# A change to a kernel

A Trainium2 kernel in raw Bass. Each change is traced through the code before it is run; then its result is given, and at the end why.

## The inputs

From the reference program:

~~~python
D_MODEL = 1024
BATCH = 1
SEQ = 128
DEPTH = 2
DEC_BATCH = 1
DEC_SEQ = 256
PAST_LEN = 128
GRID_W = 64
CHUNK = 128
Q_BLOCK = 128
SGU_GROUPS = 4
SGU_WIDTH = 256
MLA_HEADS = 4
MLA_Q_LORA = 256
MLA_KV_LORA = 128
MLA_NOPE = 64
MLA_ROPE = 32
MLA_V = 64
NA_HEADS = 4
NA_HEAD_DIM = 64
NA_WIN_ROWS = 8
NA_WIN_COLS = 16
DIFF_HEADS = 4
DIFF_QK_DIM = 64
DIFF_V_DIM = 2 * DIFF_QK_DIM
N_BRANCHES = 4
PEER_HEADS = 8
PEER_N_KEYS = 128
PEER_N_EXPERTS = PEER_N_KEYS * PEER_N_KEYS
PEER_KEY_DIM = 256
PEER_TOPK = 16
PEER_TOKEN_BLOCK = 128
ROPE_THETA = 10000.0
LN_EPS = 1e-6
NEG_BIG = -1e30
DEEPNORM_ALPHA = (2 * DEPTH) ** 0.25
DEEPNORM_BETA = (8 * DEPTH) ** -0.25
SPLITS = (SGU_WIDTH, SGU_WIDTH,
          MLA_Q_LORA, MLA_KV_LORA, MLA_ROPE,
          NA_HEADS * NA_HEAD_DIM, NA_HEADS * NA_HEAD_DIM, NA_HEADS * NA_HEAD_DIM,
          DIFF_HEADS * 2 * DIFF_QK_DIM, DIFF_HEADS * 2 * DIFF_QK_DIM, DIFF_HEADS * DIFF_V_DIM)
IN_WIDTH = sum(SPLITS)
~~~

The reference program's inputs, by name, type and shape:

~~~text
x_prompt: float32 [1, 128, 1024]
x_sample: float32 [1, 256, 1024]
cache_mla_ckv: float32 [1, 2, 128, 128]
cache_mla_krope: float32 [1, 2, 128, 32]
cache_na_k: float32 [1, 2, 128, 4, 64]
cache_na_v: float32 [1, 2, 128, 4, 64]
cache_diff_k: float32 [1, 2, 128, 4, 128]
cache_diff_v: float32 [1, 2, 128, 4, 128]
c: float32 [1, 1024]
c_ctx: float32 [1024]
w_mod: float32 [2, 1024, 6144]
b_mod: float32 [2, 6144]
w_in: float32 [2, 1024, 3232]
sgu_norm_g: float32 [2, 256]
sgu_w: float32 [2, 4, 128, 128]
sgu_b: float32 [2, 4, 128]
mla_q_norm_g: float32 [2, 256]
mla_w_uq: float32 [2, 256, 384]
mla_kv_norm_g: float32 [2, 128]
mla_w_ukv: float32 [2, 128, 512]
na_rpb: float32 [2, 4, 15, 31]
diff_lambda_q1: float32 [2, 64]
diff_lambda_k1: float32 [2, 64]
diff_lambda_q2: float32 [2, 64]
diff_lambda_k2: float32 [2, 64]
diff_norm_g: float32 [2, 128]
w_branch_a: float32 [2, 256, 1024]
w_branch_b: float32 [2, 256, 1024]
w_branch_c: float32 [2, 256, 1024]
w_branch_d: float32 [2, 512, 1024]
w_gate: float32 [2, 1024, 4096]
b_gate: float32 [2, 4096]
w_out: float32 [2, 1024, 1024]
ln1_g: float32 [2, 1024]
ln1_b: float32 [2, 1024]
peer_w_q: float32 [2, 1024, 2048]
peer_subkeys: float32 [2, 8, 2, 128, 128]
peer_u: float32 [2, 16384, 1024]
peer_v: float32 [2, 16384, 1024]
ln2_g: float32 [2, 1024]
ln2_b: float32 [2, 1024]
~~~

## The kernel

This version passes the check below. Parts that the changes do not touch are left out, as marked.

~~~python
from contextlib import ExitStack
import math
import numpy as np
import concourse.bass as bass
from concourse import mybir
F32 = mybir.dt.float32
I32 = mybir.dt.int32
U32 = mybir.dt.uint32
ALU = mybir.AluOpType
ACT = mybir.ActivationFunctionType
AX = mybir.AxisListType
P = 128
D = 1024
KD = D // P
DEPTH = 2
NT = 3
GRID_W = 64
EPS = 1e-6
ALPHA = (2 * DEPTH) ** 0.25
HEADS = 4
NOPE, ROPE, MV = 64, 32, 64
MQK = NOPE + ROPE
NA_D = 64
DQK, DV = 64, 128
PH, TOPK, NKEYS = 8, 16, 128
NEXP = NKEYS * NKEYS
KSEL = PH * TOPK
NEG_BIG = -1e30
LOWEST = -3.0e38
IN_W = 3232
AU, AV, CQ, CKV, KR, NQ, NK, NV, DQ, DK, DVO = 0, 256, 512, 768, 896, 928, 1184, 1440, 1696, 2208, 2720
C_CKV, C_KR, C_NK, C_NV, C_DK, C_DV, C_W = 0, 128, 160, 416, 672, 1184, 1696
OUT_A, OUT_B, OUT_C, OUT_D = 0, 256, 512, 768
# ... lines 34 to 36 left out
W_SLOT = 1024
W_RING = 6
TT_FIRST = [0, 3, 7, 11]
B_NQ, B_NK, B_DQ, B_DK, TT_BLOCKS = 3, 5, 7, 11, 15
TT_SRC = [[CQ, CQ + 128, CKV], [NQ, NQ + 128, NK, NK + 128],
          [DQ + 128 * i for i in range(4)], [DK + 128 * i for i in range(4)]]
TT_CACHE = {0: [(2, C_CKV)], 1: [(2, C_NK), (3, C_NK + 128)], 3: [(i, C_DK + 128 * i) for i in range(4)]}
BRANCH_K = [2, 2, 2, 4]
HEAD_LAG = 2
P_BUFS = 6
SMALL_UQ, SMALL_KV = 0, 1
S_UKV, S_SW = 0, 512
STAGES = [(0, (0,)), (0, (1, 2)), (1, (0,)), (1, (1, 2))]
LATENT, CONTEXT = (1, 3), (0, 2)
EXPERT_TILES = [(0, 0), (0, 1), (0, 2), (1, 0), (1, 1), (1, 2)]
TILE_NO = {lt: n for n, lt in enumerate(EXPERT_TILES)}
TILES = len(EXPERT_TILES)
ALL_EXPERTS = KSEL * TILES
SMALL = 8
TIGHT = (0, 3)
PAIR = 2
STEP_EXPERTS = [tuple(range(e, e + PAIR)) for e in range(0, ALL_EXPERTS, PAIR)]
ALL_STEPS = len(STEP_EXPERTS)
STEP_OF = {e: g for g, es in enumerate(STEP_EXPERTS) for e in es}
FIRST_STEP = [STEP_OF[KSEL * n] for n in range(TILES)] + [ALL_STEPS]
def done_at(tight, packed):
    out = []
    for g, es in enumerate(STEP_EXPERTS):
        n = es[0] // KSEL
        at = g + (tight if n in TIGHT else packed)
        out.append(max(at, out[-1] + (g == FIRST_STEP[n])) if out else at)
    return out
GELU_AT, WTS_AT, DIAG_AT, SUM_AT = done_at(1, 1), done_at(2, 1), done_at(3, 2), done_at(4, 2)
PLACES = SUM_AT[-1] + 1
def steps_at(when):
    out = [[] for _ in range(PLACES)]
    for p, g in enumerate(when):
        out[g].append(p)
    return out
GELU_IN, WTS_IN, DIAG_IN, SUM_IN = steps_at(GELU_AT), steps_at(WTS_AT), steps_at(DIAG_AT), steps_at(SUM_AT)
V_LAG = 6
U_SMALL, V_SMALL = 4, 7
RINGS = U_SMALL + V_SMALL
MORE = 5
PACKED = RINGS // 2 + MORE
MORE_AT = 13184
def row_slots():
    slot, use, before, uses, last = {}, {}, {}, {}, {}
    for n in range(TILES):
        for k in range(KSEL):
            e = KSEL * n + k
            if n in TIGHT:
                takes = [("u", e, k % U_SMALL, (k % U_SMALL,)), ("v", e, U_SMALL + k % V_SMALL, (U_SMALL + k % V_SMALL,))]
            else:
                c = 2 * ((k + RINGS // 2) % PACKED)
                takes = [("uv", e, RINGS + c // 2, (c, c + 1) if c < RINGS - 1 else (c + 1, c + 2))]
            for what, e, at, cells in takes:
                key = (what, e)
                slot[key] = at
                uses[at] = use[key] = uses.get(at, 0) + 1
                before[key] = [x for i, x in enumerate(last.get(c) for c in cells) if x and x not in [last.get(c) for c in cells[:i]]]
                for c in cells:
                    last[c] = key
    return slot, use, before
ROW_SLOT, ROW_USE, ROW_BEFORE = row_slots()
def rows_of_dot(e):
    return ("u" if e // KSEL in TIGHT else "uv", e)
def rows_of_sum(e):
    return ("v" if e // KSEL in TIGHT else "uv", e)
M_BANKS = 6
HEAD_GROUPS = 4
HG = PH // HEAD_GROUPS
TOPK_PIECES = 15
BEST_PIECE = 11
def spread(ap, axis, n):
    shape = list(ap.shape)
    shape[axis] = n
    return ap.broadcast_to(shape)
def heads_of(m):
    return [(i, kind, h) for kind in "BCD" for i in range(len(STAGES[m][1])) for h in range(HEADS)]
def head_step(m, w):
    heads = heads_of(m)
    scores = [("s", m, w, n) for n in range(2 if heads[w][1] == "D" else 1)] if w < len(heads) else []
    pt = [("pt", m, w - HEAD_LAG)] if 0 <= w - HEAD_LAG < len(heads) else []
    o = [("o", m, w - HEAD_LAG - 1)] if w > HEAD_LAG else []
    return scores, pt + o
def branch_items(m, b):
    ot = [("ot", m, b, k) for k in range(BRANCH_K[b])]
# ... lines 125 to 135 left out
def gates_first(m):
    return [("gate", m, 0, n) for n in range(4)]
def middle_order(m):
    heads = heads_of(m)
    per = len(heads) // 3
    for w in range(len(heads) + HEAD_LAG + 1):
# ... lines 142 to 144 left out
        if i == 0:
# ... lines 146 to 149 left out
            for n, x in enumerate(late):
                share[wait + n * (steps - wait) // len(late)].append(x)
        yield from scores
        yield from share[i]
        yield from rest
def mod_stage(l):
    return CONTEXT[l]
def modt(l, j):
    return ("modt", mod_stage(l), j, l)
def mod_by_vector(l, j):
    return l == 0 and j >= 4
def mod_items(l, parts):
    out, parts = [], list(parts)
    for n, j in enumerate(parts):
        if mod_by_vector(l, j):
            out += [("macc", mod_stage(l), j, k, l) for k in range(2)] + [modt(l, j)]
        else:
            out += [("mod", mod_stage(l), j, l)] + ([modt(l, parts[n - 1])] if n else [])
    return out if mod_by_vector(l, parts[-1]) else out + [modt(l, parts[-1])]
def stage_items(m):
    l, tiles = STAGES[m]
    T = len(tiles)
# ... lines 172 to 204 left out
    def proj(j):
        return [("proj", 1, j, i) for i in range(len(latent))]
# ... lines 207 to 221 left out
WORK = work()
PLACE = {x: n for n, x in enumerate(WORK)}
def cost(x):
    T = len(STAGES[x[1]][1])
    return {"mod": 7, "modt": 1, "macc": 6, "hT": 1, "proj": 7, "norms": 12 * T, "gate": 1.8 * T, "sgu": 1, "tt": 1,
            "mq": 2, "kv": 1, "mqt": 1, "mkt": 1, "s": 1.5, "pt": 1, "o": 1, "ot": 1, "br": 0.6 * T, "outs": 8, "gb": 1.5,
            "mix": 7, "ln1": 9, "h2T": 2, "h2": 1, "pq": 1.8 * T, "ps": 1, "topk": 12 / HEAD_GROUPS}.get(x[0], 0)
def deal(first, last, steps):
    total = sum(cost(x) for x in WORK[first:last])
    out, done, n = [], 0.0, first
    for i in range(len(steps)):
        while n < last and done < total * (i + 1) / len(steps):
            done += cost(WORK[n])
            n += 1
        out.append(n)
    return out
def schedule():
    at = [0] * PLACES
    begin = [PLACE[("begin", m)] for m in range(4)] + [len(WORK)]
    spare, start = 12, 4
    for m in CONTEXT:
        n0 = TILE_NO[(STAGES[m][0], 0)]
        lo = FIRST_STEP[n0]
        body = range(lo + (start if m else 0), FIRST_STEP[n0 + 1])
        first = begin[m + 1] if m else PLACE[("topk", m, 0, 1, 3)]
        for n in range(lo, body.start):
            at[n] = begin[m + 1]
        for n, place in zip(body, deal(first, PLACE[("topk", m + 1, 0, 0, 0)], body)):
            at[n] = place
        first, last = PLACE[("topk", m + 1, 0, 1, 2)], begin[min(m + 3, 4)]
        body = range(FIRST_STEP[n0 + 1], FIRST_STEP[n0 + (3 if m == 0 else 2)] - spare)
        for n, place in zip(body, deal(first, last, body)):
            at[n] = place
        for n in range(body.stop, min(FIRST_STEP[n0 + 3] + start, PLACES)):
            at[n] = last
    assert at == sorted(at)
    return at
def finish_items(n):
    return [("fsum", n)] + [("fg", n, q) for q in range(2)] + [("fin", n)] + [("fl", n, q) for q in range(4)]
FINISH_AT = {SUM_AT[FIRST_STEP[n + 1] - 1]: n for n in range(TILES)}
def program():
    at, g, out = schedule(), 0, []
    for place in range(len(WORK) + 1):
        while g < len(at) and at[g] <= place:
            out.append(("step", g))
            if g in FINISH_AT:
                out += finish_items(FINISH_AT[g])
            g += 1
        out += WORK[place:place + 1]
    return out
PROGRAM = program()
LATENT_SHARE = {"proj": (1, 1), "mix": (1, 1), "pq": (1, 1), "gate": (1, 1), "br": (1, 1), "ps": (1, 1), "h2": (1, 1),
                "s": (2, 3), "pt": (2, 3), "o": (2, 3), "ot": (2, 3), "tt": (2, 3), "kv": (2, 3), "mqt": (2, 3), "mkt": (2, 3)}
def vector_sums():
    at, out = schedule(), []
    for e in range(ALL_EXPERTS):
        k, place = e % KSEL, at[SUM_AT[STEP_OF[e]]]
        x = WORK[place] if place < len(WORK) else ("end", -1)
        n, of = LATENT_SHARE.get(x[0], (0, 1)) if x[1] in LATENT else (0, 1) if x[0] in ("topk", "norms", "ln1") else (1, 4)
        out.append(SMALL <= k and (k + 1) * n // of > k * n // of)
    return out
VECTOR_SUM = vector_sums()
def by_vector(e):
    return VECTOR_SUM[e]
SUM_NO, _sums = [], {True: 0, False: 0}
for _e in range(ALL_EXPERTS):
    SUM_NO.append(_sums[by_vector(_e)])
    _sums[by_vector(_e)] += 1
def sums_before(e, vector):
    return sum(by_vector(i) == vector for i in range(e))
XN_NO, _made = {}, 0
for _x in WORK:
    if _x[0] == "begin":
        for _i in range(len(STAGES[_x[1]][1])):
            _made += 1
            XN_NO["hT", _x[1], _i] = _made
    elif _x[0] == "ln1":
        _made += 1
        XN_NO["h2T", _x[1], _x[2]] = _made
EXPERT_WORK = ("step", "fsum", "fg", "fin", "fl")
FIXED_BY = {"proj": "a", "gate": "a", "sgu": "v", "mq": "v", "kv": "a", "mqt": "v", "mkt": "a", "pt": "a", "ot": "a",
            "gb": "a", "o": "v", "br": "v", "mix": "v", "fg": "a", "fl": "v"}
def evacuator(x):
    kind = x[0]
    if kind in ("hT", "h2T", "h2", "ps"):
        return "av"[x[3] % 2]
    if kind == "pq":
        return "av"[x[2] % 2]
    if kind in ("mod", "modt"):
        return "a" if x[3] else "v"
    if kind == "tt":
        return "v" if x[3] == 0 else "a"
    if kind == "s":
        i, what, h = heads_of(x[1])[x[2]]
        return "v" if what == "C" and x[1] in LATENT else "p"
    return FIXED_BY[kind]
NO_PSUM = ("begin", "macc", "norms", "outs", "ln1_rows", "ln1", "topk", "step", "fsum", "fin")
ITEMS = [x for x in PROGRAM if x[0] not in NO_PSUM]
INDEX = {x: n for n, x in enumerate(ITEMS)}
EVAC_BY = [evacuator(x) for x in ITEMS]
EVAC_COUNT = []
_seen = {"v": 0, "a": 0, "p": 0}
for _w in EVAC_BY:
    _seen[_w] += 1
    EVAC_COUNT.append(_seen[_w])
ROWS = [x[1:] for x in WORK if x[0] == "s"]
ROW_NO = {x: n for n, x in enumerate(ROWS)}
LOCAL = {x: n - ROW_NO[(x[0], 0, 0)] for n, x in enumerate(ROWS)}
D_HEADS = [x for x in ROWS if heads_of(x[0])[x[1]][1] == "D" and x[2] == 0]
C_HEADS = [x for x in ROWS if heads_of(x[0])[x[1]][1] == "C" and x[0] in LATENT]
SLOTS = []
# ... lines 333 to 352 left out
SLOT_OF = {s: n for n, s in enumerate(SLOTS)}
HEAD_SLOTS = W_RING + RINGS * D // W_SLOT
HEAD_LAST = max(n for n, s in enumerate(SLOTS) if s[1] == 0)
# ... lines 356 to 379 left out
        of = BRANCH_K[s[2]] // 2
# ... lines 381 to 386 left out
PACK = ([("mod", j, q) for j in range(12) for q in range(4)] + [("in", j, q) for j in range(7) for q in range(4)]
# ... lines 388 to 390 left out
PACK_OF = {s: n for n, s in enumerate(PACK)}
def slot_width(s):
    if s[0] == "small" and s[2] == SMALL_UQ:
        return 768
    if s[0] == "in":
        return 2 * min(512, IN_W - 512 * s[2])
    return W_SLOT
# ... lines 398 to 403 left out
        def take(n):
            at[0] += n
            return at[0] - n
        def region(o, n):
            assert o + n <= words
            return work[:, o:o + n]
# ... lines 410 to 412 left out
        self.proj = region(po, T * IN_W).rearrange("p (t n) -> p t n", t=T)
# ... lines 414 to 453 left out
        self.ln1 = region(po + D, 2 * D)
# ... lines 455 to 467 left out
M_WORDS = 25952
HEAD_BASE = 10560
def build(nc, a, outs):
    with ExitStack() as ctx:
        def sb(name, words, dt=F32):
            return ctx.enter_context(nc.sbuf_tensor(name, [P, words], dt))
        def sem(name):
            return ctx.enter_context(nc.semaphore(name))
# ... lines 476 to 490 left out
        acc = sb("acc", D)
        wdiag = sb("wdiag", SMALL * P)[:, :].rearrange("p (j n) -> p j n", j=SMALL)
        dots = sb("dots", SMALL)
        acts = sb("acts", SMALL)
        wts = sb("wts", SMALL)
        ring = sb("ring", RINGS * D)
        psum = ctx.enter_context(nc.psum_tensor("psum", [P, 8, 512], F32))
        ident = consts[:, K_ID:K_ID + P]
        ones = consts[:, K_ON:K_ON + 1]
        VIEW = [Views(work, M_WORDS, len(tiles), 0 if m else HEAD_BASE) for m, (_, tiles) in enumerate(STAGES)]
        def pair_of_rows(key):
            c = 2 * (ROW_SLOT[key] - RINGS) * D
            return ring[:, c:c + 2 * D] if c + 2 * D <= RINGS * D else work[:, MORE_AT + c - 2 * (RINGS // 2) * D:MORE_AT + c - 2 * (RINGS // 2) * D + 2 * D]
        def row(what, e):
            if e // KSEL in TIGHT:
                c = ROW_SLOT[(what, e)] * D
                return ring[:, c:c + D]
            both = pair_of_rows(("uv", e))
            return both[:, 0:D] if what == "u" else both[:, D:2 * D]
        def weights(n, width):
            p = W_PLACE[n]
            if p < W_RING:
                return wring[:, p * W_SLOT:p * W_SLOT + width]
            return ring[:, (p - W_RING) * W_SLOT:(p - W_RING) * W_SLOT + width]
        def h2_of(t):
            return h2a[:, :] if t == 0 else VIEW[LATENT[0]].h2[:, t - 1, :]
        setup_loaded, silu_done = sem("setup_loaded"), sem("silu_done")
        psum_full, dve_evac, act_evac, probs_ready = sem("psum_full"), sem("dve_evac"), sem("act_evac"), sem("probs_ready")
        w_ready = [sem(f"w_ready{i}") for i in range(HEAD_SLOTS)]
        part_used = sem("part_used")
        rows_in, cache_in, bias_in, ln1_in = (sem(n) for n in ("rows_in", "cache_in", "bias_in", "ln1_in"))
        stored, y_stored = sem("stored"), sem("y_stored")
        dve_step = sem("dve_step")
        macc_ready, xn_ready, norms_ready, new_ready, kb_ready = (
            sem(n) for n in ("macc_ready", "xn_ready", "norms_ready", "new_ready", "kb_ready"))
        cols_ready = sem("cols_ready")
        lam_in, lam_out, sq_in, sq_out, psq_in, psq_out = (sem(n) for n in ("lam_in", "lam_out", "sq_in", "sq_out", "psq_in", "psq_out"))
        negmax_ready, weights_ready = sem("negmax_ready"), sem("weights_ready")
        outs_ready, merge_done, x_ready = sem("outs_ready"), sem("merge_done"), sem("x_ready")
        best_ready, gate_exp, experts_ready = sem("best_ready"), sem("gate_exp"), sem("experts_ready")
        got = [sem(f"got{i}") for i in range(RINGS + PACKED)]
        dots_ready, gelu_ready, wts_ready, diags_made, rows_added, rows_acc = (
            sem(n) for n in ("dots_ready", "gelu_ready", "wts_ready", "diags_made", "rows_added", "rows_acc"))
        sums_ready, sums_free = sem("sums_ready"), sem("sums_free")
        def bank(name):
            return psum[:, INDEX[name] % M_BANKS, :]
        def full(eng, name):
            eng.wait_ge(psum_full, INDEX[name] + 1)
        def evacuated(eng, name):
            n = INDEX[name]
            eng.wait_ge({"v": dve_evac, "a": act_evac, "p": probs_ready}[EVAC_BY[n]], probs_count(name) if EVAC_BY[n] == "p" else EVAC_COUNT[n])
        def probs_count(name):
            return ROW_NO[name[1:]] + 1
        def all_evacuated(eng, names_):
            for who in "va":
                last = [n for n in names_ if EVAC_BY[INDEX[n]] == who]
                if last:
                    evacuated(eng, max(last, key=lambda n: INDEX[n]))
        def key_blocks(m):
            return list(range(VIEW[m].blocks))
        with nc.Block() as block:
            @block.sync
            def _(sp):
                for t in range(NT):
                    src = a["x_prompt"][0] if t == 0 else a["x_sample"][0, (t - 1) * P:t * P, :]
                    sp.dma_start(x[:, t, :], src).then_inc(setup_loaded, 16)
                sp.dma_start(consts[:, :], a["consts"]).then_inc(setup_loaded, 16)
                sp.dma_start(silu, a["cond"]).then_inc(setup_loaded, 16)
                for l in range(DEPTH):
                    sp.dma_start(cols[:, l, :], a["cols"][l]).then_inc(setup_loaded, 16)
                for n, s in enumerate(SLOTS):
                    if W_BEFORE[n] is not None:
                        before = SLOTS[W_BEFORE[n]]
                        if before in PART_NO:
                            sp.wait_ge(part_used, PART_NO[before])
                        elif before[0] == "mod" and mod_by_vector(before[2], before[3]):
                            sp.wait_ge(macc_ready, before[3] - 3)
                        else:
                            full(sp, last_item(before))
                    width = slot_width(s)
                    l, key = (s[2], (s[0],) + s[3:]) if s[0] == "mod" else (STAGES[s[1]][0], (s[0],) + s[2:])
                    sp.dma_start(weights(n, width), a["wpack"][l, PACK_OF[key], :, 0:width]).then_inc(w_ready[W_PLACE[n]], 16)
                for n, (l, t) in enumerate(EXPERT_TILES):
                    if l == DEPTH - 1:
                        sp.wait_ge(x_ready, n + 1)
                        sp.dma_start(outs[0][0] if t == 0 else outs[1][0, (t - 1) * P:t * P, :], x[:, t, :]).then_inc(y_stored, 16)
                sp.wait_ge(y_stored, 16 * NT)
                sp.wait_ge(stored, 16 * 6 * DEPTH)
            @block.tensor
            def _(pe):
                pe.wait_ge(setup_loaded, 16 * 7)
                pe.wait_ge(silu_done, 1)
                def slot(s, k):
                    n = SLOT_OF[s]
                    pe.wait_ge(w_ready[W_PLACE[n]], 16 * W_USE[n])
                    return weights(n, slot_width(s)).rearrange("p (k n) -> p k n", k=k)
                def room(name):
                    if INDEX[name] >= M_BANKS:
                        evacuated(pe, ITEMS[INDEX[name] - M_BANKS])
                    return bank(name)
                def expert_step(g):
                    for e in [e for p in SUM_IN[g] for e in STEP_EXPERTS[p] if not by_vector(e)]:
                        if e % KSEL == 0 and e:
                            pe.wait_ge(sums_free, e // KSEL)
                        pe.wait_ge(got[ROW_SLOT[rows_of_sum(e)]], 16 * ROW_USE[rows_of_sum(e)])
                        pe.wait_ge(diags_made, SUM_NO[e] + 1)
                        for q in range(2):
                            last = nc.tensor.matmul(psum[:, 6 + q, :], wdiag[:, SUM_NO[e] % SMALL, :], row("v", e)[:, 512 * q:512 * (q + 1)],
                                                    start=(e % KSEL == 0), stop=False)
                        last.then_inc(rows_added, 1)
                def expert_work(it):
                    kind, n = it[0:2]
                    if kind == "step":
                        expert_step(n)
                    elif kind == "fsum":
                        pe.wait_ge(rows_acc, sums_before(KSEL * (n + 1), True))
                        for q in range(2):
                            last = nc.tensor.matmul(psum[:, 6 + q, :], ident, acc[:, 512 * q:512 * (q + 1)], start=False, stop=True)
                        last.then_inc(sums_ready, 1)
                    elif kind in ("fg", "fl"):
# ... lines 611 to 616 left out
                        for k in range(4):
                            col = modT[l][:, 40 + 4 * q + k, c:c + 1] if kind == "fg" else cols[:, l, C_L2 + 4 * q + k:C_L2 + 4 * q + k + 1]
                            last = nc.tensor.matmul(out[:, k * P:(k + 1) * P], spread(col, 1, P), ident, start=True, stop=True)
                        last.then_inc(psum_full, 1)
                for it in PROGRAM:
# ... lines 622 to 627 left out
                    T, N = v.T, v.N
# ... lines 629 to 749 left out
                    elif kind == "kv":
# ... lines 751 to 753 left out
                        nc.tensor.matmul(out, v.TT[:, 2, b * P:(b + 1) * P], small[:, S_UKV:S_UKV + 512],
                                         start=True, stop=True).then_inc(psum_full, 1)
                    elif kind == "mqt":
                        i = it[2]
# ... lines 758 to 770 left out
                    elif kind == "s":
# ... lines 772 to 783 left out
                        else:
                            lo = 64 * n
                            q, k = v.TT[lo:lo + 64, B_DQ + h, i * P:(i + 1) * P], v.TT[lo:lo + 64, B_DK + h, 0:nk]
                        nc.tensor.matmul(out[:, 0:nk], q, k, start=True, stop=True).then_inc(psum_full, 1)
                    elif kind == "pt":
                        w = it[2]
# ... lines 790 to 838 left out
                    elif kind == "pq":
                        c = it[2]
                        out = room(it)
                        w = slot(("pq", m, c), KD)
                        for k in range(KD):
                            last = nc.tensor.matmul(out[:, 0:N], w[:, k, :], v.hT[:, k, :], start=(k == 0), stop=(k == KD - 1))
                        last.then_inc(psum_full, 1)
                    elif kind == "ps":
                        i, q = it[2:]
                        out = room(it)
                        sub = slot(("sub", m, q // 2), 8)
                        if (i, q) == (0, 0):
                            all_evacuated(pe, [("pq", m, c) for c in range(16)])
                        for n in range(4):
                            c = 4 * q + n
                            last = nc.tensor.matmul(out[:, n * P:(n + 1) * P], v.qT[:, c, i * P:(i + 1) * P], sub[:, c % 8, :], start=True, stop=True)
                        last.then_inc(psum_full, 1)
            @block.scalar
            def _(act):
                act.wait_ge(setup_loaded, 16 * 7)
                nc.scalar.activation(silu, silu, ACT.Silu).then_inc(silu_done, 1)
                def taken(ins):
                    return ins.then_inc(act_evac, 1)
                sq, psq = [0], [0]
                def square_roots(width, scale):
                    sq[0] += 1
                    act.wait_ge(sq_in, sq[0])
                    nc.scalar.activation(stat[:, 16:16 + width], stat[:, 0:width], ACT.Sqrt,
                                         bias=consts[:, K_EPS:K_EPS + 1], scale=scale).then_inc(sq_out, 1)
                def expert_step(g):
                    for p in GELU_IN[g]:
                        es = STEP_EXPERTS[p]
                        act.wait_ge(dots_ready, es[-1] + 1)
                        s = es[0] % SMALL
                        nc.scalar.activation(acts[:, s:s + len(es)], dots[:, s:s + len(es)], ACT.Gelu).then_inc(gelu_ready, 1)
                    for p in DIAG_IN[g]:
                        act.wait_ge(wts_ready, p + 1)
                        for e in STEP_EXPERTS[p]:
                            if by_vector(e):
                                continue
                            d = SUM_NO[e]
                            if d >= SMALL:
                                act.wait_ge(rows_added, d - SMALL + 1)
                            nc.scalar.activation(wdiag[:, d % SMALL, :], ident, ACT.Identity, scale=wts[:, e % SMALL:e % SMALL + 1])\
                                .then_inc(diags_made, 1)
                def expert_work(it):
                    kind, n = it[0:2]
                    if kind == "step":
                        expert_step(n)
                    elif kind == "fg":
                        q = it[2]
                        if q == 0:
                            act.wait_ge(sums_ready, n + 1)
                        full(act, it)
                        taken(nc.scalar.copy(acc[:, 512 * q:512 * (q + 1)], bank(it)))
                    elif kind == "fin":
                        psq[0] += 1
                        act.wait_ge(psq_in, psq[0])
                        nc.scalar.activation(pstat[:, 1:2], pstat[:, 0:1], ACT.Sqrt, bias=consts[:, K_EPS:K_EPS + 1]).then_inc(psq_out, 1)
                def shift_scale(it, sh, sc):
                    kind, m, i, q = it
                    l, tiles = STAGES[m]
                    c = min(tiles[0], 1)
                    full(act, it)
                    evacuated(act, modt(l, 3 if kind == "hT" else 9))
                    for k in range(4):
                        n = 4 * q + k
                        last = nc.scalar.activation(VIEW[m].hT[:, n, i * P:(i + 1) * P], bank(it)[:, k * P:(k + 1) * P], ACT.Identity,
                                                    bias=modT[l][:, sh + n, c:c + 1], scale=modT[l][:, sc + n, c:c + 1])
                    taken(last)
                for it in PROGRAM:
# ... lines 910 to 915 left out
                    T, N = v.T, v.N
# ... lines 917 to 1018 left out
                    elif kind == "ln1_rows":
                        full(act, ("ot", m, 3, 3))
                        act.dma_start(v.ln1, a["rows"][l:l + 1, R_L1G:R_W].broadcast_to([P, 2 * D])).then_inc(ln1_in, 16)
                    elif kind == "gb":
                        full(act, it)
# ... lines 1024 to 1033 left out
                    elif kind == "ps" and it[3] % 2 == 0:
                        i, q = it[2:]
                        full(act, it)
                        taken(nc.scalar.copy(v.S[i][:, 4 * q:4 * q + 4, :], bank(it).rearrange("p (c n) -> p c n", n=P)))
                    elif kind == "topk" and it[4] == BEST_PIECE:
                        t = tiles[it[2]]
                        act.wait_ge(best_ready, HEAD_GROUPS * TILE_NO[(l, t)] + it[3] + 1)
                        gt = gates[:, t * KSEL + it[3] * HG * TOPK:t * KSEL + (it[3] + 1) * HG * TOPK]
                        nc.scalar.activation(gt, gt, ACT.Exp).then_inc(gate_exp, 1)
            @block.vector
            def _(dve):
                dve.wait_ge(setup_loaded, 16 * 7)
                steps = [0]
                def step(ins):
                    steps[0] += 1
                    ins.then_inc(dve_step, 1)
                def sync():
                    dve.wait_ge(dve_step, steps[0])
                def link(ins):
                    step(ins)
                    sync()
                def taken(ins):
                    return ins.then_inc(dve_evac, 1)
                sq, psq = [0], [0]
                def roots(width):
                    sync()
                    sq[0] += 1
                    dve.sem_inc(sq_in, 1)
                    dve.wait_ge(sq_out, sq[0])
                    link(nc.vector.reciprocal(stat[:, 32:32 + width], stat[:, 16:16 + width]))
                bn = stat[:, 160:256]
                def mean_var(slot_, src, width):
                    nb = (width + 511) // 512
                    part = bn[:, 12 * (slot_ % 3):12 * (slot_ % 3) + 6 * nb]
                    for i in range(nb):
                        step(nc.vector.bn_stats(part[:, 6 * i:6 * i + 6], src[:, i * (width // nb):(i + 1) * (width // nb)]))
                    sync()
                    link(nc.vector.bn_aggr(bn[:, 36 + 2 * slot_:38 + 2 * slot_], part))
                    step(nc.vector.tensor_copy(stat[:, slot_:slot_ + 1], bn[:, 37 + 2 * slot_:38 + 2 * slot_]))
                def expert_step(g):
                    for e in [e for p in SUM_IN[g] for e in STEP_EXPERTS[p] if by_vector(e)]:
                        add_row(e)
                    if g < ALL_STEPS:
                        n = STEP_EXPERTS[g][0] // KSEL
                        l, t = EXPERT_TILES[n]
                        if g == FIRST_STEP[n]:
                            m = [n_ for n_, (l_, ts) in enumerate(STAGES) if l_ == l and t in ts][0]
                            evacuated(dve, ("h2", m, STAGES[m][1].index(t), 0))
                            evacuated(dve, ("h2", m, STAGES[m][1].index(t), 1))
                        for e in STEP_EXPERTS[g]:
                            u, key = row("u", e), rows_of_dot(e)
                            dve.wait_ge(got[ROW_SLOT[key]], 16 * ROW_USE[key])
                            nc.vector.tensor_tensor_reduce(u, u, h2_of(t), 1.0, 0.0, ALU.mult, ALU.add,
                                                           dots[:, e % SMALL:e % SMALL + 1]).then_inc(dots_ready, 1)
                    for p in WTS_IN[g]:
                        e, size = STEP_EXPERTS[p][0], len(STEP_EXPERTS[p])
                        s, tk = e % SMALL, EXPERT_TILES[e // KSEL][1] * KSEL + e % KSEL
                        dve.wait_ge(gelu_ready, p + 1)
                        if e >= SMALL:
                            dve.wait_ge(diags_made, sums_before(e - SMALL + size, False))
                        if e >= SMALL and sums_before(e - SMALL + size, True):
                            dve.wait_ge(rows_acc, sums_before(e - SMALL + size, True))
                        nc.vector.tensor_tensor(wts[:, s:s + size], acts[:, s:s + size], gates[:, tk:tk + size], ALU.mult).then_inc(wts_ready, 1)
                def add_row(e):
                    n, w, v_row = e // KSEL, wts[:, e % SMALL:e % SMALL + 1], row("v", e)
                    dve.wait_ge(wts_ready, STEP_OF[e] + 1)
                    dve.wait_ge(got[ROW_SLOT[rows_of_sum(e)]], 16 * ROW_USE[rows_of_sum(e)])
                    if SUM_NO[e] == sums_before(KSEL * n, True):
                        if n:
                            dve.wait_ge(sums_ready, n)
                        ins = nc.vector.tensor_scalar(acc[:, :], v_row, w, None, ALU.mult)
                    else:
                        dve.wait_ge(rows_acc, SUM_NO[e])
                        ins = nc.vector.scalar_tensor_tensor(out=acc[:, :], in0=v_row, scalar=w, in1=acc[:, :], op0=ALU.mult, op1=ALU.add)
                    ins.then_inc(rows_acc, 1)
                def expert_work(it):
                    kind, n = it[0:2]
# ... lines 1111 to 1115 left out
                    if kind == "fg":
# ... lines 1117 to 1119 left out
                        evacuated(dve, it)
                        link(nc.vector.tensor_tensor(psum[:, 6 + q, :], psum[:, 6 + q, :], acc[:, 512 * q:512 * (q + 1)], ALU.mult))
                        xs = x[:, t, 512 * q:512 * (q + 1)]
                        link(nc.vector.scalar_tensor_tensor(out=xs, in0=xs, scalar=ALPHA, in1=psum[:, 6 + q, :], op0=ALU.mult, op1=ALU.add))
                        if q:
                            dve.sem_inc(sums_free, 1)
                    elif kind == "fin":
                        for i in range(2):
# ... lines 1128 to 1148 left out
                def normalised(m, i, k):
                    nc.vector.tensor_scalar(VIEW[m].xn[:, i, :], x[:, STAGES[m][1][i], :], bn[:, 36 + 2 * k:37 + 2 * k], stat[:, 32 + k:33 + k],
                                            ALU.subtract, ALU.mult).then_inc(xn_ready, 1)
                def shift_scale(it, sh, sc):
                    kind, m, i, q = it
                    l, tiles = STAGES[m]
                    c = min(tiles[0], 1)
                    full(dve, it)
                    evacuated(dve, modt(l, 3 if kind == "hT" else 9))
                    for k in range(4):
                        n = 4 + k
                        last = nc.vector.tensor_scalar(VIEW[m].hT[:, n, i * P:(i + 1) * P], bank(it)[:, k * P:(k + 1) * P],
                                                       modT[l][:, sc + n, c:c + 1], modT[l][:, sh + n, c:c + 1], ALU.mult, ALU.add)
                    taken(last)
# ... lines 1163 to 1183 left out
                def rotate(dst, src, t, groups, half, kc, ks, hold):
                    cs = spread(consts[:, kc + (t - 1) * half:kc + t * half].unsqueeze(1), 1, groups)
                    sn = spread(consts[:, ks + (t - 1) * half:ks + t * half].unsqueeze(1), 1, groups)
                    x1, x2 = src[:, :, 0:half], src[:, :, half:2 * half]
                    bufs = [hold[:, i * groups * half:(i + 1) * groups * half].rearrange("p (g n) -> p g n", g=groups) for i in range(4)]
                    for b_, (u, w) in zip(bufs, [(x1, cs), (x2, sn), (x2, cs), (x1, sn)]):
                        step(nc.vector.tensor_tensor(b_, u, w, ALU.mult))
                    sync()
                    step(nc.vector.tensor_tensor(dst[:, :, 0:half], bufs[0], bufs[1], ALU.subtract))
                    return nc.vector.tensor_tensor(dst[:, :, half:2 * half], bufs[2], bufs[3], ALU.add)
                def norms(m):
                    v, (l, tiles) = VIEW[m], STAGES[m]
                    T = v.T
# ... lines 1197 to 1231 left out
                    if m in CONTEXT:
# ... lines 1233 to 1243 left out
                        link(nc.vector.tensor_scalar(rows[:, R_DG:R_DG + P], rows[:, R_DG:R_DG + P], cols[:, l, C_LI + 1:C_LI + 2], None, ALU.mult))
                def ln1(m, i):
                    v, (l, tiles) = VIEW[m], STAGES[m]
                    xt = x[:, tiles[i], :]
                    if i == 0:
                        dve.wait_ge(ln1_in, 16 * (m + 1))
                    mean_var(0, xt, D)
                    roots(1)
                    link(nc.vector.scalar_tensor_tensor(out=xt, in0=xt, scalar=bn[:, 36:37], in1=v.ln1[:, 0:D], op0=ALU.subtract, op1=ALU.mult))
                    link(nc.vector.scalar_tensor_tensor(out=xt, in0=xt, scalar=stat[:, 32:33], in1=v.ln1[:, D:2 * D], op0=ALU.mult, op1=ALU.add))
                    mean_var(0, xt, D)
                    roots(1)
                    normalised(m, i, 0)
# ... lines 1257 to 1276 left out
                def top_experts(m, i, g):
# ... lines 1278 to 1318 left out
                    link(nc.vector.tensor_scalar(selA, selA, cols[:, l, C_LO:C_LO + 1], None, ALU.add))
                    nc.vector.tensor_copy(experts[:, t * KSEL + n0:t * KSEL + n0 + HG * TOPK], selA).then_inc(experts_ready, 1)
                    dve.wait_ge(gate_exp, HEAD_GROUPS * TILE_NO[(l, t)] + g + 1)
                    link(nc.vector.tensor_reduce(stat[:, 0:HG], gt, AX.X, ALU.add))
# ... lines 1323 to 1333 left out
                for it in PROGRAM:
# ... lines 1335 to 1340 left out
                    T, N = v.T, v.N
# ... lines 1342 to 1411 left out
                    elif kind == "s":
# ... lines 1413 to 1418 left out
                        if what == "C" and m in LATENT:
# ... lines 1420 to 1426 left out
                            evacuated(dve, it)
                            nc.vector.tensor_reduce(nm, v.nbs[:, c % 2, :], AX.X, ALU.max, negate=True).then_inc(negmax_ready, 1)
                        else:
                            link(nc.vector.tensor_reduce(nm, bank(it)[:, 0:nk], AX.X, ALU.max, negate=True))
                            nc.vector.tensor_scalar(nm, nm, (MQK if what == "B" else 64) ** -0.5, None, ALU.mult).then_inc(negmax_ready, 1)
                    elif kind == "pt":
# ... lines 1433 to 1440 left out
                        if what == "D":
# ... lines 1442 to 1444 left out
                            nc.vector.scalar_tensor_tensor(out=p1, in0=p1, scalar=stat[:, 112 + r:113 + r], in1=p2,
                                                           op0=ALU.mult, op1=ALU.add).then_inc(weights_ready, 1)
                    elif kind == "o":
                        w = it[2]
# ... lines 1449 to 1474 left out
                    elif kind == "br":
# ... lines 1476 to 1478 left out
                        dst = v.merged[:, n, :] if b == 0 else v.sg[:, n % 4, :]
                        ins = nc.vector.scalar_tensor_tensor(out=dst, in0=v.sg[:, n % 4, :], scalar=1.0, in1=bank(it)[:, 0:N], op0=ALU.add, op1=ALU.mult)
                        taken(ins)
                        if b:
                            evacuated(dve, it)
                            nc.vector.tensor_tensor(v.merged[:, n, :], v.merged[:, n, :], v.sg[:, n % 4, :], ALU.add).then_inc(merge_done, 1)
                    elif kind == "mix":
                        j, i = it[2:]
                        if j == 0 and i == 0:
# ... lines 1488 to 1491 left out
                        xs = x[:, tiles[i], 512 * j:512 * (j + 1)]
                        ins = nc.vector.scalar_tensor_tensor(out=xs, in0=xs, scalar=ALPHA, in1=src, op0=ALU.mult, op1=ALU.add)
                        taken(ins)
                        evacuated(dve, it)
                    elif kind == "ln1":
                        ln1(m, it[2])
                    elif kind == "h2" and it[3] == 1:
                        full(dve, it)
                        taken(nc.vector.tensor_copy(h2_of(tiles[it[2]])[:, 512:1024], bank(it)))
                    elif kind == "pq" and it[2] % 2:
                        full(dve, it)
                        taken(nc.vector.tensor_copy(v.qT[:, it[2], :], bank(it)[:, 0:N]))
                    elif kind == "ps" and it[3] % 2:
                        i, q = it[2:]
                        full(dve, it)
                        taken(nc.vector.tensor_copy(v.S[i][:, 4 * q:4 * q + 4, :], bank(it).rearrange("p (c n) -> p c n", n=P)))
                    elif kind == "topk":
                        if it[4] == 0:
                            choosing[it[1:4]] = top_experts(*it[1:4])
                        next(choosing[it[1:4]])
            @block.gpsimd
            def _(pool):
                pool.wait_ge(setup_loaded, 16 * 7)
                def ask(what, e):
                    key = (what, e)
                    for was, b in ROW_BEFORE[key]:
                        if was == "u":
                            pool.wait_ge(dots_ready, b + 1)
                        else:
                            pool.wait_ge(rows_acc if by_vector(b) else rows_added, SUM_NO[b] + 1)
                    at = EXPERT_TILES[e // KSEL][1] * KSEL + e % KSEL
                    index = bass.IndirectOffsetOnAxis(ap=experts[:, at:at + 1], axis=0)
                    if what == "uv":
                        dst, table = pair_of_rows(key), a["peer_uv"]
                    else:
                        dst, table = row(what, e), a["peer_" + what]
                    pool.indirect_dma_start(dst, None, table, index).then_inc(got[ROW_SLOT[key]], 16)
                for n in range(TILES):
                    for k in range(KSEL):
                        e = KSEL * n + k
                        if k % (HG * TOPK) == 0:
                            pool.wait_ge(experts_ready, e // (HG * TOPK) + 1)
                        if n not in TIGHT:
                            ask("uv", e)
                            continue
                        ask("u", e)
                        if k >= V_LAG:
                            ask("v", e - V_LAG)
                    if n in TIGHT:
                        for e in range(KSEL * (n + 1) - V_LAG, KSEL * (n + 1)):
                            ask("v", e)
_OUTS = [(1, 128, 1024), (1, 256, 1024), (2, 128, 128), (2, 128, 32), (2, 128, 256), (2, 128, 256), (2, 128, 512), (2, 128, 512)]
_SHAPES = [(1, 128, 1024), (1, 256, 1024), (1, 2, 128, 128), (1, 2, 128, 32), (1, 2, 128, 4, 64), (1, 2, 128, 4, 64),
           (1, 2, 128, 4, 128), (1, 2, 128, 4, 128)]
def shape_constants():
    c = np.zeros((P, K_W), np.float32)
    c[:, K_ID:K_ID + P] = np.eye(P)
    c[:, K_ON] = 1
    col = np.arange(GRID_W)
    start = np.clip(col - 8, 0, GRID_W - 16)
    inside = (col[None] >= start[:, None]) & (col[None] < start[:, None] + 16)
    c[:, K_MA:K_MA + 256] = np.tile(np.where(inside, 0.0, NEG_BIG), (2, 4))
    c[:, K_IO:K_IO + 16] = np.arange(16)
    c[:, K_EPS] = EPS
    tok = np.arange(256)
    for half, kc, ks in ((16, K_C16, K_S16), (32, K_C32, K_S32)):
        nf = half // 2
        inv = (np.float32(10000.0) ** (-np.arange(nf, dtype=np.float32) / nf)).astype(np.float32)
        row, cc = (tok // GRID_W).astype(np.float32), (tok % GRID_W).astype(np.float32)
        ang = np.concatenate([row[:, None] * inv, cc[:, None] * inv], 1).astype(np.float32)
        for t in range(2):
            c[:, kc + t * half:kc + (t + 1) * half] = np.cos(ang[t * P:(t + 1) * P])
            c[:, ks + t * half:ks + (t + 1) * half] = np.sin(ang[t * P:(t + 1) * P])
    return c
def pack_weights(v):
    pack = np.zeros((DEPTH, len(PACK), P, W_SLOT), np.float32)
    def put(key, block):
        pack[:, PACK_OF[key], :, 0:block.shape[-1]] = block
    def rows_of(w, col, width, k0, nk):
        block = w[:, k0 * P:(k0 + nk) * P, col:col + width].reshape(DEPTH, nk, P, width)
        return block.transpose(0, 2, 1, 3).reshape(DEPTH, P, nk * width)
    for key in PACK:
        if key[0] in ("mod", "in", "out"):
            w = v[{"mod": "w_mod", "in": "w_in", "out": "w_out"}[key[0]]]
            put(key, rows_of(w, key[1] * 512, min(512, w.shape[2] - key[1] * 512), 2 * key[2], 2))
        elif key[0] == "pq":
            put(key, rows_of(v["peer_w_q"], key[1] * P, P, 0, KD))
        elif key[0] == "gate":
            put(key, rows_of(v["w_gate"], key[1] * D + key[2] * P, P, 0, KD))
        elif key[0] == "branch":
            k = BRANCH_K[key[1]]
# ... lines 1583 to 1617 left out
def kernel(**inputs):
    import concourse.bacc as _bacc
    from concourse.bass_utils import run_bass_kernel_spmd as _run
    nc = _bacc.Bacc("TRN2", target_bir_lowering=False, num_devices=1)
    arrays = {f"in_{n}": w for n, w in layouts({k: np.asarray(w) for k, w in inputs.items()}).items()}
    a = {n[3:]: nc.dram_tensor(n, w.shape, F32, kind="ExternalInput").ap() for n, w in arrays.items()}
    outs = [nc.dram_tensor(f"out_{i}", s, F32, kind="ExternalOutput").ap() for i, s in enumerate(_OUTS)]
    build(nc, a, outs)
    r = _run(nc, [arrays], core_ids=[0])
    return tuple(r.results[0][f"out_{i}"].reshape(s) for i, s in enumerate(_SHAPES))
~~~

## The check

Each version is built for the chip and then run in the instruction-level simulator with its race detector on. The run must end, and the outputs must be finite and agree with the reference within bounds. A version can fail by a data race, a semaphore race, a deadlock, NaN or inf, wrong values, a read of memory that it has not written, or a refusal by the build. The simulator fills memory that was never written with NaN and refuses most reads of bytes that still belong to an earlier tile.

## Change 1, to the kernel above

~~~diff
--- before.py
+++ after.py
@@ -75,6 +75,7 @@
     return out
 GELU_IN, WTS_IN, DIAG_IN, SUM_IN = steps_at(GELU_AT), steps_at(WTS_AT), steps_at(DIAG_AT), steps_at(SUM_AT)
 V_LAG = 6
+SUM_BEHIND = 9
 U_SMALL, V_SMALL = 4, 7
 RINGS = U_SMALL + V_SMALL
 MORE = 5
@@ -270,25 +271,25 @@
         out += WORK[place:place + 1]
     return out
 PROGRAM = program()
-LATENT_SHARE = {"proj": (1, 1), "mix": (1, 1), "pq": (1, 1), "gate": (1, 1), "br": (1, 1), "ps": (1, 1), "h2": (1, 1),
-                "s": (2, 3), "pt": (2, 3), "o": (2, 3), "ot": (2, 3), "tt": (2, 3), "kv": (2, 3), "mqt": (2, 3), "mkt": (2, 3)}
-def vector_sums():
+def acc_sums():
     at, out = schedule(), []
     for e in range(ALL_EXPERTS):
         k, place = e % KSEL, at[SUM_AT[STEP_OF[e]]]
         x = WORK[place] if place < len(WORK) else ("end", -1)
-        n, of = LATENT_SHARE.get(x[0], (0, 1)) if x[1] in LATENT else (0, 1) if x[0] in ("topk", "norms", "ln1") else (1, 4)
+        n, of = (1, 2) if e // KSEL in TIGHT else (0, 1) if x[0] in ("topk", "norms", "ln1") else (1, 4)
         out.append(SMALL <= k and (k + 1) * n // of > k * n // of)
     return out
-VECTOR_SUM = vector_sums()
-def by_vector(e):
-    return VECTOR_SUM[e]
+ACC_SUM = acc_sums()
+def in_acc(e):
+    return ACC_SUM[e]
 SUM_NO, _sums = [], {True: 0, False: 0}
 for _e in range(ALL_EXPERTS):
-    SUM_NO.append(_sums[by_vector(_e)])
-    _sums[by_vector(_e)] += 1
-def sums_before(e, vector):
-    return sum(by_vector(i) == vector for i in range(e))
+    SUM_NO.append(_sums[in_acc(_e)])
+    _sums[in_acc(_e)] += 1
+def scaled_before(e):
+    return sum(in_acc(i) and i // KSEL in TIGHT for i in range(e))
+def sums_before(e, added):
+    return sum(in_acc(i) == added for i in range(e))
 XN_NO, _made = {}, 0
 for _x in WORK:
     if _x[0] == "begin":
@@ -529,8 +530,8 @@
         outs_ready, merge_done, x_ready = sem("outs_ready"), sem("merge_done"), sem("x_ready")
         best_ready, gate_exp, experts_ready = sem("best_ready"), sem("gate_exp"), sem("experts_ready")
         got = [sem(f"got{i}") for i in range(RINGS + PACKED)]
-        dots_ready, gelu_ready, wts_ready, diags_made, rows_added, rows_acc = (
-            sem(n) for n in ("dots_ready", "gelu_ready", "wts_ready", "diags_made", "rows_added", "rows_acc"))
+        dots_ready, gelu_ready, wts_ready, diags_made, rows_scaled, rows_added, rows_acc = (
+            sem(n) for n in ("dots_ready", "gelu_ready", "wts_ready", "diags_made", "rows_scaled", "rows_added", "rows_acc"))
         sums_ready, sums_free = sem("sums_ready"), sem("sums_free")
         def bank(name):
             return psum[:, INDEX[name] % M_BANKS, :]
@@ -589,7 +590,7 @@
                         evacuated(pe, ITEMS[INDEX[name] - M_BANKS])
                     return bank(name)
                 def expert_step(g):
-                    for e in [e for p in SUM_IN[g] for e in STEP_EXPERTS[p] if not by_vector(e)]:
+                    for e in [e for p in SUM_IN[g] for e in STEP_EXPERTS[p] if not in_acc(e)]:
                         if e % KSEL == 0 and e:
                             pe.wait_ge(sums_free, e // KSEL)
                         pe.wait_ge(got[ROW_SLOT[rows_of_sum(e)]], 16 * ROW_USE[rows_of_sum(e)])
@@ -874,7 +875,12 @@
                     for p in DIAG_IN[g]:
                         act.wait_ge(wts_ready, p + 1)
                         for e in STEP_EXPERTS[p]:
-                            if by_vector(e):
+                            if in_acc(e):
+                                if e // KSEL in TIGHT:
+                                    key = rows_of_sum(e)
+                                    act.wait_ge(got[ROW_SLOT[key]], 16 * ROW_USE[key])
+                                    nc.scalar.activation(row("v", e), row("v", e), ACT.Identity, scale=wts[:, e % SMALL:e % SMALL + 1])\
+                                        .then_inc(rows_scaled, 1)
                                 continue
                             d = SUM_NO[e]
                             if d >= SMALL:
@@ -1071,7 +1077,7 @@
                     link(nc.vector.bn_aggr(bn[:, 36 + 2 * slot_:38 + 2 * slot_], part))
                     step(nc.vector.tensor_copy(stat[:, slot_:slot_ + 1], bn[:, 37 + 2 * slot_:38 + 2 * slot_]))
                 def expert_step(g):
-                    for e in [e for p in SUM_IN[g] for e in STEP_EXPERTS[p] if by_vector(e)]:
+                    for e in [e for p in SUM_IN[g] for e in STEP_EXPERTS[p] if in_acc(e) and e // KSEL not in TIGHT]:
                         add_row(e)
                     if g < ALL_STEPS:
                         n = STEP_EXPERTS[g][0] // KSEL
@@ -1091,7 +1097,9 @@
                         dve.wait_ge(gelu_ready, p + 1)
                         if e >= SMALL:
                             dve.wait_ge(diags_made, sums_before(e - SMALL + size, False))
-                        if e >= SMALL and sums_before(e - SMALL + size, True):
+                        if e >= SMALL and scaled_before(e - SMALL + size):
+                            dve.wait_ge(rows_scaled, scaled_before(e - SMALL + size))
+                        if e >= SMALL and sums_before(e - SMALL + size, True) > scaled_before(e - SMALL + size):
                             dve.wait_ge(rows_acc, sums_before(e - SMALL + size, True))
                         nc.vector.tensor_tensor(wts[:, s:s + size], acts[:, s:s + size], gates[:, tk:tk + size], ALU.mult).then_inc(wts_ready, 1)
                 def add_row(e):
@@ -1512,13 +1520,30 @@
             @block.gpsimd
             def _(pool):
                 pool.wait_ge(setup_loaded, 16 * 7)
+                sums = [e for e in range(ALL_EXPERTS) if in_acc(e) and e // KSEL in TIGHT]
+                summed = [0]
+                def add_row(e):
+                    n = e // KSEL
+                    pool.wait_ge(rows_scaled, scaled_before(e) + 1)
+                    if SUM_NO[e] == sums_before(KSEL * n, True):
+                        if n:
+                            pool.wait_ge(sums_free, n)
+                        ins = nc.gpsimd.tensor_copy(acc[:, :], row("v", e))
+                    else:
+                        pool.wait_ge(rows_acc, SUM_NO[e])
+                        ins = nc.gpsimd.tensor_tensor(acc[:, :], acc[:, :], row("v", e), ALU.add)
+                    ins.then_inc(rows_acc, 1)
+                def add_rows_before(e):
+                    while summed[0] < len(sums) and sums[summed[0]] < e:
+                        add_row(sums[summed[0]])
+                        summed[0] += 1
                 def ask(what, e):
                     key = (what, e)
                     for was, b in ROW_BEFORE[key]:
                         if was == "u":
                             pool.wait_ge(dots_ready, b + 1)
                         else:
-                            pool.wait_ge(rows_acc if by_vector(b) else rows_added, SUM_NO[b] + 1)
+                            pool.wait_ge(rows_acc if in_acc(b) else rows_added, SUM_NO[b] + 1)
                     at = EXPERT_TILES[e // KSEL][1] * KSEL + e % KSEL
                     index = bass.IndirectOffsetOnAxis(ap=experts[:, at:at + 1], axis=0)
                     if what == "uv":
@@ -1534,12 +1559,15 @@
                         if n not in TIGHT:
                             ask("uv", e)
                             continue
+                        add_rows_before(e - SUM_BEHIND)
                         ask("u", e)
                         if k >= V_LAG:
                             ask("v", e - V_LAG)
                     if n in TIGHT:
                         for e in range(KSEL * (n + 1) - V_LAG, KSEL * (n + 1)):
+                            add_rows_before(e + V_LAG - SUM_BEHIND)
                             ask("v", e)
+                        add_rows_before(KSEL * (n + 1))
 _OUTS = [(1, 128, 1024), (1, 256, 1024), (2, 128, 128), (2, 128, 32), (2, 128, 256), (2, 128, 256), (2, 128, 512), (2, 128, 512)]
 _SHAPES = [(1, 128, 1024), (1, 256, 1024), (1, 2, 128, 128), (1, 2, 128, 32), (1, 2, 128, 4, 64), (1, 2, 128, 4, 64),
            (1, 2, 128, 4, 128), (1, 2, 128, 4, 128)]
~~~

### Trace

1. The diff, hunk by hunk.
 - Constants: adds `SUM_BEHIND = 9`.
 - `vector_sums` becomes `acc_sums`. Tiles in `TIGHT` (0 and 3) take `(1, 2)`, the others `(0, 1)` or `(1, 4)`. `by_vector` becomes `in_acc`, and `scaled_before` is new.
 - Semaphores: adds `rows_scaled`.
 - Tensor queue: only a rename in the filter.
 - Scalar queue, `DIAG_IN` loop: a tight `in_acc` row is scaled in place in `ring`, incrementing `rows_scaled`.
 - Vector queue: `add_row` is limited to non-tight tiles. The wait before a `wts` write is split between `rows_scaled` and `rows_acc`.
 - Gpsimd queue: gains its own `add_row` on `acc`, `add_rows_before`, and three calls to it between the gathers.

2. Which rows go to `acc`? For tight tiles `SMALL <= k and (k + 1) * 1 // 2 > k * 1 // 2` holds for odd k from 9 to 127, which is 60 rows per tile. Even k, and odd k below 8, go through the diagonal matmul. So 123, 125 and 127 are in `acc` for tile 0, with `scaled_before(125) + 1` = 59 and `scaled_before(127) + 1` = 60.

3. Are the new operands legal? The gpsimd instructions are `tensor_copy(acc[:, :], row("v", e))` and `tensor_tensor(acc, acc, row, ALU.add)`. Both touch only SBUF (`acc`, `ring`), and the Trainium skill's GPSIMD page bars that engine from PSUM alone. The scalar activation reads and writes `ring` in fp32 with a `[P, 1]` scale, a form this kernel already uses with `wdiag`. Nothing is refused here.

4. Is the in-place scaling ordered? The scalar queue waits `got[...]` at `16 * ROW_USE[key]` and `wts_ready` at p + 1 before it. Gpsimd reads the row after `pool.wait_ge(rows_scaled, scaled_before(e) + 1)`. The slot's next gather waits `rows_acc` at `SUM_NO[b] + 1`. Gather, scale, add and refill are chained.

5. Is `acc` ordered across its writers? Within a tile, each gpsimd add waits `rows_acc` at `SUM_NO[e]`, which is needed because that engine's cores are not ordered by program order. At tile 1 the vector engine waits `sums_ready` 1, which follows the `fsum` wait on all of tile 0's `rows_acc`. At tile 3 gpsimd waits `sums_free` 3, which is incremented after the linked multiply that reads `acc` for tile 2. The increments of `rows_acc` by two engines are therefore ordered by these hand-overs. Whether the left-out parts of `expert_work` use `acc` in `fin` or `fl` cannot be seen.

6. Does the vector engine's `wts` wait hold? Slots e - 8 and e - 7 have as readers the diagonal activation (`diags_made`) or the scaling (`rows_scaled`), and in packed tiles `add_row` (`rows_acc`). All are covered. In tile 3 the last condition is true as soon as tiles 1 and 2 have any `acc` row, so the vector engine then also waits for gpsimd's add of row e - 7. That is stricter than needed, so it raises the question of a cycle.

7. Can the middle of a tight tile cycle? Take step g with rows 2g and 2g + 1. Before `ask("u", 2g + 1)` gpsimd adds rows below 2g + 1 - 9 = 2g - 8, the newest being 2g - 9, of step g - 5. Its scaling is at `DIAG_AT` = g - 2, after its `wts` at `WTS_AT` = g - 3. Both places come before place g in every queue, and their dots need only rows already asked for.
 The refill of v row e needs row e - 7. Row e is asked for after u row e + 6, when rows below e - 3 have been added. The middle of the tile therefore advances, and so does the extra wait of step 6: row e - 7 is added before u row e + 3, while the vector engine reaches that wait only after the dots of e + 4 and e + 5.

8. First trips: for e = 0 to 18, `add_rows_before(e - 9)` has nothing below row 9 to add. At e = 19 the bound is 10, so row 9 (step 4) is added. It was weighted at place 6 and scaled at place 7, which needs dots up to row 13 (`GELU_IN[7]` is step 6). Those rows were asked for. It closes.

9. Last trip of tile 0. The tail loop runs e = 122 to 127 with `add_rows_before(e + 6 - 9)`. At e = 127 the bound is 124, so row 123 of step 61 is added. Its `wts` is at place 63, after dots 126 and 127, which were asked for. Its scaling is at place 64, where the scalar queue first does `GELU_IN[64]` = step 63 with `dots_ready` 128. That is reachable. Then `ask("v", 127)` is issued.

10. Then comes `add_rows_before(KSEL * (n + 1))`, with bound 128. It must add rows 125 (step 62) and 127 (step 63) before the loop goes on to n = 1 and issues `ask("uv", 128)`. For row 125 gpsimd waits `rows_scaled` >= 59.

11. Who gives increment 59? The scalar queue gives it in `DIAG_IN` at place 62 + 3 = 65, after `act.wait_ge(wts_ready, 63)`. The vector engine writes the `wts` of step 62 at `WTS_AT` = 62 + 2 = 64.
 Inside `expert_step(64)` on the vector queue, the dots of `STEP_EXPERTS[64]` = (128, 129) come before the `WTS_IN[64]` loop, each behind `dve.wait_ge(got[ROW_SLOT[key]], 16 * ROW_USE[key])`. Row 128 belongs to tile 1, and its gather is `ask("uv", 128)`, which stands on the gpsimd queue behind the wait of step 10.

12. Does anything break that loop? `done_at` can only raise a place (`max(at, out[-1] + ...)`), never lower it, so the weights of step 62 stay at place 64 or later. No other engine gathers rows. `got` for packed slots (numbers from 11 up) is incremented only by the uv gathers, so the wait for row 128 cannot be met early.
 The scalar queue is held a second time: at place 65 it first runs `GELU_IN[65]`, which includes step 64, and waits `dots_ready` 130. The vector engine never issues those dots. Semaphore values at the stop are `rows_scaled` 58, `wts_ready` 62 and `dots_ready` 128.

13. The same shape would recur at the end of tile 3 (row 512 behind rows 509 and 511), but it is never reached.

14. Weighing. Ring rows, `acc` and `wts` are ordered in the printed lines, and the gpsimd operands are legal. The finding is a cycle fixed by queue order, independent of timing. Gpsimd waits for the scaling of row 125, which waits for `wts` of step 62. That stands on the vector queue behind the dot of row 128, whose gather stands behind gpsimd's wait. The forecast is a deadlock at the end of tile 0.

Verdict before the run: it deadlocks (chance of passing: 3 in 100).

### Result

The version deadlocked.

~~~text
DeadlockException: Deadlock detected!
simulate(): machine quiescent with 18 timeline(s) still parked — deadlock:
  Core 0: ACT waits for DVE, DVE waits for PL, PL waits for ACT.
  Core 0: ACT is stuck at I-10059 (Activation, kernel.py:874): dots_ready (Sem172) is 128 and must be >= 130. DVE I-26401 (ISA, kernel.py:1092) would add 1, but comes 1 instruction after I-15527, where DVE is stuck; 639 more instructions would add to it.
  Core 0: DVE is stuck at I-15527 (CustomDveAnt, kernel.py:1092): got16 (Sem167) is 0 and must be >= 16. PL I-22784 (DMACopy, kernel.py:1553) would add 16, but comes 5 instructions after I-22776, where PL is stuck; 51 more instructions would add to it.
  Core 0: PL is stuck at I-22776 (E
~~~

## Trying a fix

Steps 10 to 12 found it. ACT's `dots_ready` 128 against 130, DVE's `got16` 0 against 16 and PL's unissued gather are that cycle; PL's line is cut. The trailing flush must move behind later gathers: row 125 needs rows to 129, row 127 to 131, but `ask("uv", 135)` reuses 127's slot.

~~~diff
--- before.py
+++ after.py
@@ -1558,4 +1558,5 @@
                             pool.wait_ge(experts_ready, e // (HG * TOPK) + 1)
                         if n not in TIGHT:
+                            add_rows_before(e - V_SMALL)
                             ask("uv", e)
                             continue
@@ -1568,5 +1569,4 @@
                             add_rows_before(e + V_LAG - SUM_BEHIND)
                             ask("v", e)
-                        add_rows_before(KSEL * (n + 1))
 _OUTS = [(1, 128, 1024), (1, 256, 1024), (2, 128, 128), (2, 128, 32), (2, 128, 256), (2, 128, 256), (2, 128, 512), (2, 128, 512)]
 _SHAPES = [(1, 128, 1024), (1, 256, 1024), (1, 2, 128, 128), (1, 2, 128, 32), (1, 2, 128, 4, 64), (1, 2, 128, 4, 64),
~~~

With `V_SMALL` = 7, row 125 is added before gather 133 and row 127 before 135, after rows 129 and 131 were asked for. Tile 3 ends alike: 509 before 517, 511 before 519. The `fsum` of tile 0 still precedes tile 1's first vector sum. The risks are an unseen use of `acc` in left-out finish lines and a race on it in tile 3. The counts close, so a pass is more likely. Chance of passing: 77 in 100.

The patched version passed the check.

The pass confirms that moving the two late adds into the next tile's gathers breaks the cycle; the patched version was not run on a chip. It cures the fault: all 60 rows of each tight tile still go through gpsimd. Gather 133 now stands behind the add of row 125, though tile 1 does not refill that row's slot. Gather 135 had to wait for the add of row 127 in any case, since it refills that row's slot. Tile 3's end is mended by the same line.

## Why change 1 failed

The rule is from the code: a queue passes no wait whose increment lies behind that queue's own later work. Before the change the vector engine added the `acc` rows, so no gpsimd wait stood between row 127's gathers and `ask("uv", 128)` except those for a free slot and for `experts_ready`. A chip would hang too: the waits can never be met, the first hang cause the Trainium skill's page on debugging hangs lists.

The trace in hindsight. The forecast was right, and steps 10 to 12 decided it. One reason is false, though the verdict does not rest on it: step 5 says the wait on `rows_acc` between gpsimd adds is needed because that engine's cores are not ordered. The Trainium skill's GPSIMD page gives that hazard for partitions that a different core wrote, while here every operand of the adds starts at partition 0 and each core reads back only the part of `acc` it wrote itself. Step 13's repeat at tile 3 was not reached by the failing run; the patched version removes that drain as well. Step 5 left open whether left-out parts of `expert_work` use `acc`. The patched version keeps those hand-overs and passed with the race detector, which settles that doubt in the simulator only.

To carry over. When work that depends on other engines' later steps is put on the queue that also issues the gathers, check each wait that comes with it, and each end-of-tile drain above all: the increment that is waited for must be reachable without anything that stands behind the wait on that queue, a later gather included. Trace this at the tile boundary, where the other engines' next step already needs the next tile's rows.
